# A change to a kernel

A Trainium2 kernel in Tile. Each change is traced through the code before it is run; then its result is given, and at the end why.

## The inputs

From the reference program:

~~~python
D_MODEL = 1024
BATCH = 1
SEQ = 1024
DEPTH = 1
PLE_DIM = 256
LRU_WIDTH = D_MODEL
LRU_BLOCKS = 8
LRU_BLOCK = LRU_WIDTH // LRU_BLOCKS
CONV_WIDTH = 4
LRU_C = 8.0
GLA_HEADS = 4
GLA_DK = D_MODEL // 2 // GLA_HEADS
GLA_DV = D_MODEL // GLA_HEADS
GLA_GATE_RANK = 16
GLA_TAU = 16.0
GLA_CHUNK = 64
PEER_HEADS = 8
PEER_KEYS = 128
PEER_EXPERTS = PEER_KEYS * PEER_KEYS
PEER_TOPK = 16
PEER_QDIM = 128
PEER_HALF = PEER_QDIM // 2
PEER_TOKEN_BLOCK = 128
DN_ALPHA = (2.0 * DEPTH) ** 0.25
DN_BETA = (8.0 * DEPTH) ** -0.25
LN_EPS = 1e-5
RMS_EPS = 1e-6
IN_SPLITS = (LRU_WIDTH, LRU_WIDTH, GLA_HEADS * GLA_DK, GLA_HEADS * GLA_DK,
             GLA_HEADS * GLA_DV, GLA_HEADS * GLA_DV, GLA_GATE_RANK, D_MODEL, D_MODEL)
IN_WIDTH = sum(IN_SPLITS)
kernel_name = "hawk_gla_peer_deepnorm_hybrid"
_first_inputs = setup_inputs
~~~

The reference program's inputs, by name, type and shape:

~~~text
x: float32 [1, 1024, 1024]
p: float32 [1, 1, 1024, 256]
w_in: float32 [1, 1024, 7184]
conv_w: float32 [1, 4, 1024]
conv_b: float32 [1, 1024]
lru_wr: float32 [1, 8, 128, 128]
lru_br: float32 [1, 8, 128]
lru_wi: float32 [1, 8, 128, 128]
lru_bi: float32 [1, 8, 128]
lru_lambda: float32 [1, 1024]
gla_wf2: float32 [1, 16, 512]
gla_bf: float32 [1, 512]
gla_norm_g: float32 [1, 1024]
w_out: float32 [1, 1024, 1024]
ln1_g: float32 [1, 1024]
ln1_b: float32 [1, 1024]
peer_wq: float32 [1, 1024, 1024]
peer_subkeys: float32 [1, 8, 2, 128, 64]
peer_u: float32 [1, 16384, 1024]
peer_v: float32 [1, 16384, 1024]
ple_gate_w: float32 [1, 1024, 1024]
ple_proj_w: float32 [1, 256, 1024]
ln2_g: float32 [1, 1024]
ln2_b: float32 [1, 1024]
~~~

## The kernel

This version passes the check below. Parts that the changes do not touch are left out, as marked.

~~~python
from contextlib import ExitStack
import concourse.bass as bass
import concourse.tile as tile
from concourse import mybir
from concourse.masks import make_identity
from concourse._compat import with_exitstack
F32 = mybir.dt.float32
F32R = mybir.dt.float32r
BF16 = mybir.dt.bfloat16
I32 = mybir.dt.int32
U32 = mybir.dt.uint32
AF = mybir.ActivationFunctionType
ALU = mybir.AluOpType
AX = mybir.AxisListType
PSUM = bass.MemoryType.PSUM
P = 128
T = 1024
D = 1024
KD = D // P
HT = 512
UT = 256
NH = T // HT
TT = HT // P
HEADS = 8
TOPK = 16
NSEL = HEADS * TOPK
KEYS = 128
ALPHA = 2.0 ** 0.25
LN_EPS = 1e-5
RMS_EPS = 1e-6
# ... lines 31 to 36 stand in the diff
    nc = tc.nc
# ... lines 38 to 54 stand in the diff
    g_d = dram.tile([KEYS // 8, P, HT // 16, 8, 16], F32, name="g_d")
    sc_d = dram.tile([T // P, P, HEADS, 2 * KEYS], F32, name="sc_d")
    def pz(name):
        return ps.tile([P, 512], F32, name=name, tag="pz", bufs=3)
    ident = const.tile([P, P], F32, name="ident")
    make_identity(nc, ident)
    ones = mconst.tile([P, 1], F32, name="ones")
    nc.vector.memset(ones, 1.0)
    zeros_bf = mconst.tile([P, P], BF16, name="zeros_bf")
    nc.vector.memset(zeros_bf, 0.0)
    def load(name, src, shape):
        t = mconst.tile(shape, F32, name=name)
        nc.sync.dma_start(t, src)
        return t
    conv_w = load("conv_w", a["conv_w"], [P, 8, 4])
    conv_b = load("conv_b", a["conv_b"], [P, 8])
# ... lines 71 to 73 left out
    gla_bf = load("gla_bf", a["gla_bf"], [P, 4])
    gla_g = load("gla_norm_g", a["gla_norm_g"], [P, 8])
    wf2 = load("gla_wf2", a["gla_wf2"], [16, 512])
    wfl = load("w_flow", a["w_flow"], [P, KD, 16])
    subk = load("subkeys", a["subkeys"], [P, HEADS, KEYS])
    nc.vector.tensor_scalar(gla_g, gla_g, 0.5, None, op0=ALU.mult)
    def row_bcast(t, src):
        nc.sync.dma_start(t, bass.AP(tensor=src.tensor, offset=src.offset, ap=[[0, P], [1, D]]))
# ... lines 82 to 88 stand in the diff
    j32i = mconst.tile([P, 1], I32, name="j32i")
    nc.vector.tensor_single_scalar(j32i, jcol, 31, op=ALU.bitwise_and)
    irow = mconst.tile([P, 32], I32, name="irow")
    nc.gpsimd.iota(irow, pattern=[[1, 32]], base=0, channel_multiplier=0)
    lmask = mconst.tile([P, 6, 32], F32, name="lmask")
    jsh = mconst.tile([P, 1], I32, name="jsh")
    ish = mconst.tile([P, 32], I32, name="ish")
    jf = mconst.tile([P, 1], F32, name="jf")
    i_f = mconst.tile([P, 32], F32, name="i_f")
    for n, s in enumerate((16, 8, 4, 2, 1)):
        sh = s.bit_length() - 1
        nc.vector.tensor_single_scalar(jsh, j32i, sh, op=ALU.logical_shift_right)
# ... lines 101 to 115 left out
    c4 = mconst.tile([P, 8], F32, name="c4")
# ... lines 117 to 120 left out
    nc.scalar.activation(e0, e0, AF.Exp, scale=-1.0)
    nc.vector.tensor_scalar(e1, e0, 2.0, None, op0=ALU.add)
    nc.vector.reciprocal(e1, e1)
    nc.vector.tensor_mul(e0, e0, e1)
    nc.vector.tensor_mul(e1, e0, e0)
    nc.vector.memset(e2, 1.0 / 17.0)
    for n in (15, 13, 11, 9, 7, 5, 3, 1):
        nc.vector.tensor_mul(e2, e2, e1)
        nc.vector.tensor_scalar(e2, e2, 1.0 / n, None, op0=ALU.add)
    nc.vector.scalar_tensor_tensor(e2, e2, 2.0, e0, op0=ALU.mult, op1=ALU.mult)
# ... lines 131 to 140 stand in the diff
    def mm3(o, wh, wl, xh, xl, first, last):
        nc.tensor.matmul(o, wh, xh, start=first, stop=False)
        nc.tensor.matmul(o, wh, xl, start=False, stop=False)
        nc.tensor.matmul(o, wl, xh, start=False, stop=last)
    def weights(src, name, shape):
        raw = wpool.tile(shape, F32, name=f"raw_{name}", tag="wraw")
        nc.sync.dma_start(raw, src)
        h = wpool.tile(shape, F32R, name=f"wh_{name}", tag="wh")
        l = wpool.tile(shape, F32R, name=f"wl_{name}", tag="wl")
        split(h, l, raw)
        return h, l
    def matT(src, X, name):
        wh, wl = weights(src, name, [P, KD, P])
# ... lines 154 to 160 stand in the diff
        kk = kd // n
        W = [weights(src[:, j * kk:(j + 1) * kk], name, [P, kk, 256]) for j in range(n)]
        for c in range(TT):
# ... lines 164 to 172 stand in the diff
    nc.vector.memset(h_last, 0.0)
    S = []
    for h in range(4):
        s_t = mconst.tile([P, 256], F32, name=f"S{h}")
        nc.vector.memset(s_t, 0.0)
        S.append(s_t)
    def lru_block(hf, n, X, m):
        zx = lru.tile([P, 3 + HT], F32, name="zx")
# ... lines 181 to 225 stand in the diff
        split(wh, wl, wfl)
        o = pz("pfl")
        for k in range(KD):
            mm3(o[:16], wh[:, k], wl[:, k], X[0][:, k], X[1][:, k], k == 0, k == KD - 1)
        fl = gla.tile([16, HT], F32, name="fl")
        nc.scalar.activation(fl, o[:16], AF.Copy)
        return fl
    def gla_head(hf, h, X, fl, m):
        o = pz("pf")
        nc.tensor.matmul(o, wf2[:, h * P:(h + 1) * P], fl, start=True, stop=True)
# ... lines 236 to 249 stand in the diff
        o = matT(a["w_z"][20 + h], X, "zk")
        k_ = gla.tile([P, HT], F32, name="k_")
        nc.scalar.activation(k_, o, AF.Copy)
# ... lines 253 to 266 stand in the diff
        pb = pz("pb")
        for c in range(TT):
            nc.tensor.matmul(pb[:, c * P:(c + 1) * P], rn[:, c:c + 1].to_broadcast([P, P]), ident, start=True, stop=True)
# ... lines 270 to 275 stand in the diff
            tr = gla.tile([P, HT], F32, name="tr")
            nc.scalar.activation(tr, o, AF.Tanh, scale=0.5)
            nc.vector.scalar_tensor_tensor(tr, tr, 1.0, o, op0=ALU.add, op1=ALU.mult)
            nc.vector.tensor_mul(oT[:, e], oT[:, e], tr)
            o = matT(a["w_z"][48 + n], X, "gb")
            tb = gla.tile([P, HT], F32, name="tb", tag="tr")
# ... lines 282 to 309 stand in the diff
            else:
                nc.vector.tensor_mul(Qv[:, :, 0, :], Qv[:, :, 0, :], Pv[:, :, 1, s - 1:s].to_broadcast([P, nb, s]))
            nc.vector.tensor_mul(Pv[:, :, 1, :], Pv[:, :, 1, :], Pv[:, :, 0, s - 1:s].to_broadcast([P, nb, s]))
# ... lines 313 to 323 stand in the diff
            nc.tensor.matmul(A[0:64, 64:128], ks[64][:, c, :], qs[64][:, c, :], start=False, stop=False,
                             skip_group_check=True)
            for b in range(2):
                nc.tensor.matmul(A[64 * b:64 * b + 32, 64 * b + 32:64 * b + 64], ks[32][:, 2 * c + b, :],
                                 qs[32][:, 2 * c + b, :], start=False, stop=b == 1, skip_group_check=True)
            for n, s in enumerate((16, 8, 4, 2, 1, 0)):
                kk = ks[s] if s else k_
                qq = qs[s] if s else q
                for b in range(4):
                    bs = slice(c * P + 32 * b, c * P + 32 * b + 32)
                    nc.tensor.matmul(B[32 * b:32 * b + 32, n, :], kk[:, bs], qq[:, bs], start=True, stop=True,
                                     skip_group_check=True)
            Bm = gla.tile([P, 6, 32], F32, name="Bm")
            nc.vector.tensor_mul(Bm, B, lmask)
            Dg = gla.tile([P, 32], F32, name="Dg")
            nc.vector.tensor_reduce(Dg, Bm.rearrange("p l i -> p i l"), axis=AX.X, op=ALU.add)
            AT = gla.tile([P, 4, 32], F32, name="AT", bufs=2)
# ... lines 341 to 363 stand in the diff
        return h, l
    def mixer(hf):
        X = act_split("x")
        for k in range(KD):
            raw = wpool.tile([P, HT], F32, name="xraw", tag="wraw")
            nc.sync.dma_start(raw, a["xT"][:, k, hf * HT:(hf + 1) * HT])
            split(X[0][:, k], X[1][:, k], raw)
# ... lines 371 to 379 stand in the diff
    def layer_norm(y, o, g, b, w):
        st = small.tile([P, 2, 6], F32, name=f"st{w}")
        for j in range(2):
            nc.vector.bn_stats(st[:, j], y[:, j * 512:(j + 1) * 512])
        mv = small.tile([P, 2], F32, name=f"mv{w}")
        nc.vector.bn_aggr(mv, st)
        rs = small.tile([P, 1], F32, name=f"rs{w}")
        nc.scalar.activation(rs, mv[:, 1:2], AF.Sqrt, bias=eps_l)
        nc.vector.reciprocal(rs, rs)
        nc.vector.tensor_scalar(o, y, mv[:, 0:1], rs, op0=ALU.subtract, op1=ALU.mult)
        nc.vector.tensor_mul(o, o, g)
        nc.vector.tensor_add(o, o, b)
    def post(hf, m):
        M = act_split("m")
        for k in range(KD):
            nc.scalar.activation(M[0][:, k], m[:, k], AF.Copy, scale=0.5)
            nc.vector.scalar_tensor_tensor(M[1][:, k], m[:, k], 0.5, M[0][:, k], op0=ALU.mult, op1=ALU.subtract)
        y = gla.tile([P, TT, D], F32, name="y", tag="m")
        for c in range(TT):
            t0 = hf * HT + c * P
            nc.sync.dma_start(y[:, c], a["x"][t0:t0 + P])
        for j in range(4):
# ... lines 402 to 408 stand in the diff
        for c in range(TT):
            layer_norm(y[:, c], y[:, c], ln1_g, ln1_b, 1)
            nc.sync.dma_start(x1_d[hf * TT + c], y[:, c])
            for k4 in range(2):
                o = pz("pt")
                for k in range(4):
                    kk = 4 * k4 + k
                    nc.tensor.transpose(o[:, k * P:(k + 1) * P], y[:, c, kk * P:(kk + 1) * P], ident)
                ov = o.rearrange("p (k t) -> p k t", k=4)
                split(X[0][:, 4 * k4:4 * k4 + 4, c * P:(c + 1) * P], X[1][:, 4 * k4:4 * k4 + 4, c * P:(c + 1) * P], ov)
        if tap:
            tap(f"x1_{hf}", y)
        for h in range(HEADS):
# ... lines 422 to 424 left out
            sc = gla.tile([P, TT, 256], F32, name="sc_st", tag="v")
            o = [pz(f"psc{hp}") for hp in range(2)]
            for c in range(TT):
                ts = slice(c * P, (c + 1) * P)
                for hp in range(2):
                    pp = slice(64 * hp, 64 * hp + 64)
                    nc.tensor.matmul(o[hp][:, ts], qh[pp, ts], subk[pp, h], start=True, stop=True)
            for hp in range(2):
                nc.scalar.activation(sc[:, :, hp * KEYS:(hp + 1) * KEYS], o[hp].rearrange("p (c k) -> p c k", c=TT), AF.Copy)
            for c in range(TT):
                nc.sync.dma_start(sc_d[hf * TT + c, :, h], sc[:, c])
        E = []
        for k in range(2):
# ... lines 438 to 528 stand in the diff
        for s in range(NSEL):
            ug = gath.tile([P, D], F32, name="ug", tag="rows")
# ... lines 531 to 562 stand in the diff
        bt = gath.tile([P, D], F32, name="bt", tag="rows")
        nc.sync.dma_start(bt, base_d[ti])
        for e in range(2):
            es = slice(e * 512, (e + 1) * 512)
            nc.vector.scalar_tensor_tensor(bt[:, es], bt[:, es], 0.5, ffn[:, es], op0=ALU.mult, op1=ALU.add)
        layer_norm(bt, bt, ln2_g, ln2_b, 2)
        nc.sync.dma_start(out[ti * P:(ti + 1) * P], bt)
    def dense_gates(R, g_p, hps):
        for tb in range(HT // 16):
            T3 = R[tb * 16 // P]
            gs = g_p.tile([P, KEYS, 16], F32, name="gst", tag="g")
            for q in range(4):
                o = hps.tile([P, 4, KEYS], F32, name="pg", tag="h")
                for r in range(4):
                    t = (tb * 16 + q * 4 + r) % P
                    oj = g_p.tile([P, P], F32, name="oj", bufs=4)
                    nc.vector.tensor_scalar(oj, iota128, T3[:, 1, t:t + 1], None, op0=ALU.is_equal)
                    oi = g_p.tile([P, P], F32, name="oi", bufs=4)
                    nc.vector.tensor_scalar(oi, iota128, T3[:, 0, t:t + 1], T3[:, 2, t:t + 1], op0=ALU.is_equal,
# ... lines 582 to 587 stand in the diff
        with ExitStack() as dctx:
            g_p = dctx.enter_context(tc.tile_pool(name="g_p", bufs=2))
            d_p = dctx.enter_context(tc.tile_pool(name="d_p", bufs=3))
            hps = dctx.enter_context(tc.tile_pool(name="hps", bufs=2, space=PSUM))
            vps = dctx.enter_context(tc.tile_pool(name="vps", bufs=4, space=PSUM))
            acc = [d_p.tile([P, D], F32, name=f"acc{c}", bufs=1) for c in range(TT)]
            dense_gates(R, g_p, hps)
# ... lines 595 to 602 left out
            def load_g(g):
                G = []
# ... lines 605 to 609 left out
            def hidden(g, i, G):
                o = hps.tile([P, HT], F32, name="ph", tag="h")
                for n in range(2):
                    uh, ul = split_d(a["uT"][8 * g + i, :, 4 * n:4 * n + 4], "u", [P, 4, P])
                    for k in range(4):
                        mm3(o, uh[:, k], ul[:, k], X[0][:, 4 * n + k], X[1][:, 4 * n + k], n + k == 0, n * k == 3)
                w = d_p.tile([P, HT], F32, name="w", bufs=2)
                nc.scalar.activation(w, o, AF.Gelu)
                for q in range(2):
                    wq = w[:, 256 * q:256 * q + 256].rearrange("p (b t) -> p b t", t=16)
                    nc.vector.tensor_mul(wq, wq, G[q][:, :, i])
# ... lines 621 to 626 stand in the diff
                o = [vps.tile([P, 512], F32, name=f"pv{c}", tag="v") for c in range(TT)]
                for i in range(8):
                    r = (8 * g + i) * P
                    vh, vl = split_d(a["peer_v"][r:r + P, es], "v", [P, 512])
# ... lines 631 to 636 stand in the diff
                    else:
                        nc.vector.tensor_add(acc[c][:, es], acc[c][:, es], o[c])
            G = load_g(0)
            W = [hidden(0, i, G) for i in range(8)]
            for g in range(NG):
                value(g, W, 0)
                Wn = []
                if g + 1 < NG:
                    G = load_g(g + 1)
                    Wn += [hidden(g + 1, i, G) for i in range(RING - 8)]
                value(g, W, 1)
# ... lines 648 to 664 stand in the diff
        return np.ascontiguousarray(x)
    def cols(w, n):
        k = w.shape[0] // P
        return c(w.reshape(k, P, n, w.shape[1] // n).transpose(2, 1, 0, 3))
    g = {n: np.asarray(v) for n, v in i.items()}
    w = g["w_in"][0]
    o = {}
    o["xT"] = c(g["x"][0].T.reshape(KD, P, T).transpose(1, 0, 2))
    o["x"] = c(g["x"][0])
    o["w_z"] = cols(np.concatenate([w[:, :5120], w[:, 5136:]], axis=1), 56)
    o["w_flow"] = c(w[:, 5120:5136].reshape(KD, P, 16).transpose(1, 0, 2))
    o["conv_w"] = c(g["conv_w"][0].reshape(4, 8, P).transpose(2, 1, 0))
    for n in ("conv_b", "lru_br", "lru_bi", "lru_lambda", "gla_norm_g"):
# ... lines 678 to 685 stand in the diff
    o["ple_proj_w"] = cols(g["ple_proj_w"][0], 4)
    o["peer_wq"] = cols(g["peer_wq"][0], 8)
    for n in ("ln1_g", "ln1_b", "ln2_g", "ln2_b"):
        o[n] = c(g[n][0])
    o["subkeys"] = c(g["peer_subkeys"][0].transpose(1, 3, 0, 2).reshape(P, HEADS, KEYS))
    o["pT"] = c(g["p"][0, 0].T.reshape(2, P, T).transpose(1, 0, 2))
    o["uT"] = c(g["peer_u"][0].reshape(KEYS, KEYS, KD, P).transpose(0, 3, 2, 1))
# ... lines 693 to 711 left out
~~~

## The check

Each version is built for the chip and then run in the instruction-level simulator with its race detector on. The run must end, and the outputs must be finite and agree with the reference within bounds. A version can fail by a data race, a semaphore race, a deadlock, NaN or inf, wrong values, a read of memory that it has not written, or a refusal by the build. The simulator fills memory that was never written with NaN and refuses most reads of bytes that still belong to an earlier tile. Tile gives a tile its slot at its first write; tiles of one tag take their slots in the order in which the code first writes them, while other ready work may be reordered; a deadlock over slots is found when the kernel is built. The race detector takes semaphore waits and drains, with what follows from them, as order. Queue order serves between TensorE's matmuls and transposes, except in the row-tile case below; on another engine it does not order a compute instruction's write after an earlier compute instruction's read, whatever the distance. It also counts as data races, when nothing orders them, two engines on one PSUM bank and 32-partition quadrant, reads included; two matmuls from different row tiles of one tiling mode into one bank and quadrant; and two Pool instructions in which different Q7 cores both read or both write the same 16 partitions, the cores being counted from each operand's start partition. A wait on an engine's compute instruction covers its earlier compute instructions. Most reads of SBUF or PSUM bytes last written under another tensor's name are refused, padding included.

## Change 1, to the kernel above

~~~diff
--- before.py
+++ after.py
@@ -31,6 +31,8 @@
 NEG = -3.0e38
 ROWS = 6
 RING = 10
+RATE = (0.75, 0.5, 0.65)
+ORDER = "GABGAGAGBGAGBGBGG"
 LEVELS = (1, 2, 4, 8, 16, 32, 64)
 @with_exitstack
 def kernel_body(ctx: ExitStack, tc: tile.TileContext, a: dict, out: bass.AP, tap=None):
@@ -38,17 +40,18 @@
     const = ctx.enter_context(tc.tile_pool(name="const", bufs=1))
     acts = ctx.enter_context(tc.tile_pool(name="acts", bufs=1))
     peer = ctx.enter_context(tc.tile_pool(name="peer", bufs=1))
-    keep = ctx.enter_context(tc.tile_pool(name="keep", bufs=4))
+    keep = ctx.enter_context(tc.tile_pool(name="keep", bufs=3))
+    rt = ctx.enter_context(tc.tile_pool(name="rt", bufs=1))
     small = ctx.enter_context(tc.tile_pool(name="small", bufs=2))
     gath = ctx.enter_context(tc.tile_pool(name="gath", bufs=ROWS))
     ps_f = ctx.enter_context(tc.tile_pool(name="ps_f", bufs=1, space=PSUM))
     dram = ctx.enter_context(tc.tile_pool(name="dram", bufs=1, space=bass.MemoryType.DRAM))
     mctx = ctx.enter_context(ExitStack())
+    lru = mctx.enter_context(tc.tile_pool(name="lru", bufs=2))
+    gla = mctx.enter_context(tc.tile_pool(name="gla", bufs=1))
+    wpool = mctx.enter_context(tc.tile_pool(name="wpool", bufs=2))
     mconst = mctx.enter_context(tc.tile_pool(name="mconst", bufs=1))
-    wpool = mctx.enter_context(tc.tile_pool(name="wpool", bufs=2))
-    lru = mctx.enter_context(tc.tile_pool(name="lru", bufs=1))
-    gla = mctx.enter_context(tc.tile_pool(name="gla", bufs=1))
-    rt = mctx.enter_context(tc.tile_pool(name="rt", bufs=1))
+    psg = mctx.enter_context(tc.tile_pool(name="psg", bufs=1, space=PSUM))
     ps = mctx.enter_context(tc.tile_pool(name="ps", bufs=1, space=PSUM))
     x1_d = dram.tile([T // P, P, D], F32, name="x1_d")
     base_d = dram.tile([T // P, P, D], F32, name="base_d")
@@ -82,7 +85,7 @@
         return t
     iota128 = const.tile([P, P], F32, name="iota128")
     nc.gpsimd.iota(iota128, pattern=[[1, P]], base=0, channel_multiplier=0, allow_small_or_imprecise_dtypes=True)
-    iota16 = mconst.tile([P, TOPK], F32, name="iota16")
+    iota16 = const.tile([P, TOPK], F32, name="iota16")
     nc.gpsimd.iota(iota16, pattern=[[1, TOPK]], base=0, channel_multiplier=0, allow_small_or_imprecise_dtypes=True)
     jcol = mconst.tile([P, 1], I32, name="jcol")
     nc.gpsimd.iota(jcol, pattern=[[0, 1]], base=0, channel_multiplier=1)
@@ -131,10 +134,36 @@
     nc.vector.tensor_scalar(c4, lam, -1.0, 0.0, op0=ALU.mult, op1=ALU.max)
     nc.vector.tensor_add(c4, c4, e2)
     nc.vector.tensor_scalar(c4, c4, 4.0, None, op0=ALU.mult)
+    nz = mconst.tile([P, 8], F32, name="nz")
+    nc.vector.tensor_scalar(nz, c4, -2.0, None, op0=ALU.mult)
+    half = mconst.tile([P, 1], F32, name="half")
+    nc.vector.memset(half, 0.5)
+    minus1 = mconst.tile([P, 1], F32, name="minus1")
+    nc.vector.memset(minus1, -1.0)
+    ngla_bf = mconst.tile([P, 4], F32, name="ngla_bf")
+    nc.vector.tensor_scalar(ngla_bf, gla_bf, -1.0, None, op0=ALU.mult)
+    QS, KS = {}, {}
+    for lv in (1, 2, 4, 8, 16):
+        QS[lv] = mconst.tile([P, UT], F32, name=f"qs{lv}")
+        nc.gpsimd.memset(QS[lv], 0.0)
+        if lv > 1:
+            KS[lv] = mconst.tile([P, UT], F32, name=f"ks{lv}")
+            nc.gpsimd.memset(KS[lv], 0.0)
     eps_r = mconst.tile([P, 1], F32, name="eps_r")
     nc.vector.memset(eps_r, RMS_EPS)
     eps_l = const.tile([P, 1], F32, name="eps_l")
     nc.vector.memset(eps_l, LN_EPS)
+    flow = {"it": None, "credit": 0.0, "rate": 0.0}
+    def pump(t):
+        if flow["it"] is None:
+            return
+        flow["credit"] += t * flow["rate"]
+        while flow["credit"] > 0:
+            try:
+                flow["credit"] -= next(flow["it"])
+            except StopIteration:
+                flow["it"] = None
+                return
     def split(h, l, src):
         nc.scalar.activation(h, src, AF.Copy)
         nc.vector.tensor_tensor(l, src, h, op=ALU.subtract)
@@ -154,7 +183,10 @@
         o = pz(f"p{name}")
         for k in range(KD):
             mm3(o, wh[:, k], wl[:, k], X[0][:, k], X[1][:, k], k == 0, k == KD - 1)
+        pump(5.2)
         return o
+    def rows(X):
+        return [[x[:, k] for k in range(KD)] for x in X]
     def mat(src, X, name, kd, done):
         o = [pz(f"p{name}{c}").rearrange("p (c e) -> p c e", c=2) for c in range(TT // 2)]
         n = max(kd // 4, 1)
@@ -164,9 +196,10 @@
             ts = slice(c * P, (c + 1) * P)
             for k in range(kd):
                 wh, wl = W[k // kk]
-                mm3(o[c // 2][:, c % 2], X[0][:, k, ts], X[1][:, k, ts], wh[:, k % kk], wl[:, k % kk],
+                mm3(o[c // 2][:, c % 2], X[0][k][:, ts], X[1][k][:, ts], wh[:, k % kk], wl[:, k % kk],
                     k == 0, k == kd - 1)
             done(c, o[c // 2][:, c % 2])
+            pump(0.33 * kd)
     conv_tail = mconst.tile([P, 8, 3], F32, name="conv_tail")
     nc.vector.memset(conv_tail, 0.0)
     h_last = mconst.tile([P, 8], F32, name="h_last")
@@ -181,45 +214,50 @@
         nc.vector.tensor_copy(zx[:, :3], conv_tail[:, n])
         o = matT(a["w_z"][n], X, "zx")
         nc.scalar.activation(zx[:, 3:], o, AF.Copy)
+        ua = lru.tile([P, HT], F32, name="ua")
+        nc.scalar.activation(ua, o, AF.Identity, bias=conv_b[:, n:n + 1], scale=conv_w[:, n, 3:4])
         if hf + 1 < NH:
             nc.vector.tensor_copy(conv_tail[:, n], zx[:, HT:HT + 3])
-        wr = lru.tile([P, P], F32, name="wr", bufs=2)
-        wi = lru.tile([P, P], F32, name="wi", bufs=2)
-        nc.sync.dma_start(wr, a["lru_wr"][n])
-        nc.sync.dma_start(wi, a["lru_wi"][n])
-        ua = lru.tile([P, HT], F32, name="ua")
-        nc.vector.tensor_scalar(ua, zx[:, 3:], conv_w[:, n, 3:4], conv_b[:, n:n + 1], op0=ALU.mult, op1=ALU.add)
+        wri = lru.tile([P, 2, P], F32, name="wri")
+        nc.sync.dma_start(wri, a["lru_wri"][n])
         for j in (2, 1, 0):
             nc.vector.scalar_tensor_tensor(ua, zx[:, j:j + HT], conv_w[:, n, j:j + 1], ua, op0=ALU.mult, op1=ALU.add)
+        yield
         pr = pz("pr")
-        nc.tensor.matmul(pr, wr, ua, start=True, stop=True)
+        nc.tensor.matmul(pr, wri[:, 0], ua, start=True, stop=True)
         pi = pz("pi")
-        nc.tensor.matmul(pi, wi, ua, start=True, stop=True)
+        nc.tensor.matmul(pi, wri[:, 1], ua, start=True, stop=True)
+        pump(1.7)
         r = lru.tile([P, HT], F32, name="r")
         nc.scalar.activation(r, pr, AF.Sigmoid, bias=lru_br[:, n:n + 1])
         iu = lru.tile([P, HT], F32, name="iu")
         nc.scalar.activation(iu, pi, AF.Sigmoid, bias=lru_bi[:, n:n + 1])
         nc.vector.tensor_mul(iu, iu, ua)
+        c0 = lru.tile([P, HT], F32, name="c0", tag="gy")
+        nc.scalar.activation(c0, r, AF.Exp, scale=nz[:, n:n + 1])
         nc.scalar.activation(r, r, AF.Tanh, scale=c4[:, n:n + 1])
+        nc.scalar.activation(c0, c0, AF.Identity, bias=half, scale=0.5)
         c = lru.tile([P, HT], F32, name="c")
-        nc.vector.tensor_scalar(c, r, 1.0, None, op0=ALU.add)
-        nc.vector.reciprocal(c, c)
+        nc.vector.scalar_tensor_tensor(c, r, 1.0, c0, op0=ALU.add, op1=ALU.mult)
+        nc.vector.scalar_tensor_tensor(c, c, 2.0, c0, op0=ALU.subtract, op1=ALU.mult)
         nc.scalar.activation(r, r, AF.Sqrt)
-        nc.vector.scalar_tensor_tensor(iu, iu, 2.0, c, op0=ALU.mult, op1=ALU.mult)
+        nc.vector.scalar_tensor_tensor(iu, iu, -2.0, c, op0=ALU.mult, op1=ALU.mult)
         nc.vector.tensor_mul(iu, iu, r)
-        nc.vector.tensor_scalar(c, c, 2.0, -1.0, op0=ALU.mult, op1=ALU.add)
-        h = lru.tile([P, HT], F32, name="h")
-        nc.vector.tensor_tensor_scan(h, c, iu, h_last[:, n:n + 1], op0=ALU.mult, op1=ALU.add)
+        nc.scalar.activation(c, c, AF.Identity, bias=minus1, scale=-2.0)
+        nc.vector.tensor_tensor_scan(iu, c, iu, h_last[:, n:n + 1], op0=ALU.mult, op1=ALU.add)
         if hf + 1 < NH:
-            nc.vector.tensor_copy(h_last[:, n:n + 1], h[:, HT - 1:HT])
+            nc.vector.tensor_copy(h_last[:, n:n + 1], iu[:, HT - 1:HT])
+        yield
         o = matT(a["w_z"][8 + n], X, "zy")
         gy = lru.tile([P, HT], F32, name="gy")
         nc.scalar.activation(gy, o, AF.Gelu)
-        nc.vector.tensor_mul(h, h, gy)
+        nc.vector.tensor_mul(iu, iu, gy)
+        yield
         o = matT(a["w_z"][40 + n], X, "ga")
         tg = lru.tile([P, HT], F32, name="tg", tag="gy")
         nc.scalar.activation(tg, o, AF.Tanh, scale=0.5)
-        nc.vector.scalar_tensor_tensor(m[:, n], tg, 1.0, h, op0=ALU.add, op1=ALU.mult)
+        nc.vector.scalar_tensor_tensor(m[:, n], tg, 1.0, iu, op0=ALU.add, op1=ALU.mult)
+        yield
     def gla_flow(X):
         wh = gla.tile([P, KD, 16], F32R, name="wfh")
         wl = gla.tile([P, KD, 16], F32R, name="wfl_")
@@ -236,14 +274,17 @@
         al = gla.tile([P, HT], F32, name="al")
         ab = gla.tile([P, HT], F32, name="ab")
         nc.scalar.activation(ab, o, AF.Abs, bias=gla_bf[:, h:h + 1])
-        nc.vector.tensor_scalar(al, o, gla_bf[:, h:h + 1], 0.0, op0=ALU.add, op1=ALU.min)
+        nc.scalar.activation(al, o, AF.Relu, bias=ngla_bf[:, h:h + 1], scale=-1.0)
         nc.scalar.activation(ab, ab, AF.Exp, scale=-1.0)
         nc.scalar.activation(ab, ab, AF.Ln, bias=1.0)
-        nc.vector.tensor_sub(al, al, ab)
-        nc.scalar.activation(al, al, AF.Tanh, scale=1.0 / 32.0)
-        nc.vector.tensor_scalar(al, al, -1.0, 1.0, op0=ALU.mult, op1=ALU.add)
-        nc.vector.reciprocal(al, al)
-        nc.vector.tensor_scalar(al, al, 2.0, -1.0, op0=ALU.mult, op1=ALU.add)
+        nc.vector.tensor_add(al, al, ab)
+        c0 = gla.tile([P, HT], F32, name="c0", tag="tr")
+        nc.scalar.activation(c0, al, AF.Exp, scale=-1.0 / 16.0)
+        nc.scalar.activation(al, al, AF.Tanh, scale=-1.0 / 32.0)
+        nc.scalar.activation(c0, c0, AF.Identity, bias=half, scale=0.5)
+        nc.vector.scalar_tensor_tensor(al, al, 1.0, c0, op0=ALU.subtract, op1=ALU.mult)
+        nc.vector.scalar_tensor_tensor(al, al, 2.0, c0, op0=ALU.add, op1=ALU.mult)
+        nc.scalar.activation(al, al, AF.Identity, bias=minus1, scale=2.0)
         o = matT(a["w_z"][16 + h], X, "zq")
         q_ = gla.tile([P, HT], F32, name="q_")
         nc.scalar.activation(q_, o, AF.Copy, scale=128.0 ** -0.5)
@@ -253,14 +294,21 @@
         v = gla.tile([P, TT, 256], F32, name="v")
         def v_done(c, o):
             nc.scalar.activation(v[:, c], o, AF.Copy)
-        mat(a["w_v"][h], X, "zv", KD, v_done)
+        mat(a["w_v"][h], rows(X), "zv", KD, v_done)
+        yield
         oT = gla.tile([P, 2, HT], F32, name="oT")
-        pn = pz("pn")
         for u in range(HT // UT):
-            gla_unit(hf, h, u, al[:, u * UT:(u + 1) * UT], q_[:, u * UT:(u + 1) * UT], k_[:, u * UT:(u + 1) * UT],
-                     v[:, u * UT // P:(u + 1) * UT // P], oT[:, :, u * UT:(u + 1) * UT], pn)
+            yield from gla_unit(hf, h, u, al[:, u * UT:(u + 1) * UT], q_[:, u * UT:(u + 1) * UT],
+                                k_[:, u * UT:(u + 1) * UT], v[:, u * UT // P:(u + 1) * UT // P],
+                                oT[:, :, u * UT:(u + 1) * UT])
         if tap and hf == 0:
             tap(f"oT{h}", oT)
+        sq = gla.tile([P, 2, HT], F32, name="sq", tag="v")
+        nc.scalar.activation(sq, oT, AF.Square)
+        pn = pz("pn")
+        for g in range(TT):
+            for e in range(2):
+                nc.tensor.matmul(pn[:, g:g + 1], sq[:, e, g * P:(g + 1) * P], ones, start=e == 0, stop=e == 1)
         rn = gla.tile([P, TT], F32, name="rn")
         nc.scalar.activation(rn, pn[:, :TT], AF.Sqrt, bias=eps_r, scale=1.0 / 256.0)
         nc.vector.reciprocal(rn, rn)
@@ -270,6 +318,7 @@
         for e in range(2):
             n = 2 * h + e
             nc.vector.scalar_tensor_tensor(oT[:, e], oT[:, e], gla_g[:, n:n + 1], pb, op0=ALU.mult, op1=ALU.mult)
+        yield
         for e in range(2):
             n = 2 * h + e
             o = matT(a["w_z"][32 + n], X, "gr")
@@ -282,28 +331,27 @@
             nc.scalar.activation(tb, o, AF.Tanh, scale=0.5)
             nc.vector.scalar_tensor_tensor(oT[:, e], tb, 1.0, oT[:, e], op0=ALU.add, op1=ALU.mult)
             nc.vector.tensor_add(m[:, n], m[:, n], oT[:, e])
-    def gla_unit(hf, h, u, Pd, q, k_, v, oT, pn):
+        yield
+    def gla_unit(hf, h, u, Pd, q, k_, v, oT):
         qs, ks = {}, {}
         Qd = gla.tile([P, UT], F32, name="Qd")
         for s in LEVELS:
             nb = UT // (2 * s)
             Pv = Pd.rearrange("p (n two s) -> p n two s", two=2, s=s)
             Qv = Qd.rearrange("p (n two s) -> p n two s", two=2, s=s)
+            qv = q.rearrange("p (n two s) -> p n two s", two=2, s=s)
+            kv = k_.rearrange("p (n two s) -> p n two s", two=2, s=s)
             if s <= 16:
-                qs[s] = gla.tile([P, UT], F32, name=f"qs{s}")
-                nc.vector.tensor_mul(qs[s], q, Pd)
-                if s == 1:
-                    ks[s] = k_
-                else:
-                    ks[s] = gla.tile([P, UT], F32, name=f"ks{s}")
-                    nc.vector.tensor_mul(ks[s], k_, Qd)
+                qs[s] = QS[s]
+                ks[s] = KS[s] if s > 1 else k_
+                qo = qs[s].rearrange("p (n two s) -> p n two s", two=2, s=s)[:, :, 1, :]
+                ko = ks[s].rearrange("p (n two s) -> p n two s", two=2, s=s)[:, :, 0, :]
             else:
-                qs[s] = gla.tile([P, nb, s], F32, name=f"qs{s}")
-                ks[s] = gla.tile([P, nb, s], F32, name=f"ks{s}")
-                qv = q.rearrange("p (n two s) -> p n two s", two=2, s=s)
-                kv = k_.rearrange("p (n two s) -> p n two s", two=2, s=s)
-                nc.vector.tensor_mul(qs[s], qv[:, :, 1, :], Pv[:, :, 1, :])
-                nc.vector.tensor_mul(ks[s], kv[:, :, 0, :], Qv[:, :, 0, :])
+                qo = qs[s] = gla.tile([P, nb, s], F32, name=f"qs{s}")
+                ko = ks[s] = gla.tile([P, nb, s], F32, name=f"ks{s}")
+            nc.vector.tensor_mul(qo, qv[:, :, 1, :], Pv[:, :, 1, :])
+            if s > 1:
+                nc.vector.tensor_mul(ko, kv[:, :, 0, :], Qv[:, :, 0, :])
             if s == 1:
                 nc.vector.tensor_copy(Qv[:, :, 0, :], Pv[:, :, 1, :])
                 nc.vector.memset(Qv[:, :, 1, :], 1.0)
@@ -313,11 +361,11 @@
         qP = gla.tile([P, UT], F32, name="qP")
         nc.vector.tensor_mul(qP, q, Pd)
         nc.vector.tensor_mul(Qd, k_, Qd)
-        sq = gla.tile([P, 2, UT], F32, name="sq", tag="ab")
+        yield
         for c in range(UT // P):
             cs = slice(c * P, (c + 1) * P)
             g = u * (UT // P) + c
-            pA = ps.tile([P, 320], F32, name="pA", tag="pA")
+            pA = psg.tile([P, 320], F32, name="pA")
             A = pA[:, :P]
             B = pA[:, P:].rearrange("p (l i) -> p l i", i=32)
             nc.tensor.matmul(A, zeros_bf, zeros_bf, start=True, stop=False, skip_group_check=True)
@@ -341,23 +389,22 @@
             nc.vector.tensor_tensor(AT, Dg[:, None, :].to_broadcast([P, 4, 32]),
                                     bmask[:, :, None].to_broadcast([P, 4, 32]), op=ALU.mult)
             nc.vector.tensor_add(AT, AT, A.rearrange("p (b i) -> p b i", b=4))
-            po = ps.tile([P, 2, P], F32, name="po", tag="po")
+            po = psg.tile([P, 2, P], F32, name="po")
             for e in range(2):
                 es = slice(e * P, (e + 1) * P)
                 nc.tensor.matmul(po[:, e], S[h][:, es], qP[:, cs], start=True, stop=False)
                 nc.tensor.matmul(po[:, e], v[:, c, es], AT, start=False, stop=True)
             nc.scalar.activation(oT[:, :, cs], po, AF.Copy)
-            nc.scalar.activation(sq[:, :, cs], po, AF.Square)
-            for e in range(2):
-                nc.tensor.matmul(pn[:, g:g + 1], sq[:, e, cs], ones, start=e == 0, stop=e == 1, skip_group_check=True)
             if hf + 1 < NH or g + 1 < TT:
-                pk = ps.tile([P, 384], F32, name="pk", tag="pk")
+                pk = psg.tile([P, 384], F32, name="pk")
                 nc.tensor.transpose(pk[:, :P], Qd[:, cs], ident)
                 kT = gla.tile([P, P], F32, name="kT", bufs=2)
                 nc.scalar.activation(kT, pk[:, :P], AF.Copy)
                 nc.tensor.matmul(pk[:, P:], kT, v[:, c, :], start=True, stop=True)
                 nc.vector.scalar_tensor_tensor(S[h], S[h], Pd[:, (c + 1) * P - 1:(c + 1) * P], pk[:, P:],
                                                op0=ALU.mult, op1=ALU.add)
+            pump(2.5)
+            yield
     def act_split(name):
         h = acts.tile([P, KD, HT], F32R, name=f"{name}h", tag="acth")
         l = acts.tile([P, KD, HT], F32R, name=f"{name}l", tag="actl")
@@ -371,9 +418,13 @@
         m = gla.tile([P, KD, HT], F32, name="m")
         fl = gla_flow(X)
         for h in range(4):
-            lru_block(hf, 2 * h, X, m)
-            lru_block(hf, 2 * h + 1, X, m)
-            gla_head(hf, h, X, fl, m)
+            A = lru_block(hf, 2 * h, X, m)
+            B = lru_block(hf, 2 * h + 1, X, m)
+            G = gla_head(hf, h, X, fl, m)
+            for x in ORDER:
+                next({"A": A, "B": B, "G": G}[x])
+            for x in (A, B, G):
+                assert next(x, None) is None
         if tap:
             tap(f"m{hf}", m)
         return m
@@ -402,7 +453,7 @@
             js = slice(j * 256, (j + 1) * 256)
             def mix_done(c, o):
                 nc.vector.scalar_tensor_tensor(y[:, c, js], y[:, c, js], ALPHA, o, op0=ALU.mult, op1=ALU.add)
-            mat(a["w_out"][j], M, "mix", KD, mix_done)
+            mat(a["w_out"][j], rows(M), "mix", KD, mix_done)
         X = act_split("x1")
         ln1_g = row_bcast(gla.tile([P, D], F32, name="ln1_g", tag="v"), a["ln1_g"])
         ln1_b = row_bcast(gla.tile([P, D], F32, name="ln1_b", tag="oT"), a["ln1_b"])
@@ -438,91 +489,122 @@
             raw = wpool.tile([P, HT], F32, name="eraw", tag="wraw")
             nc.sync.dma_start(raw, a["pT"][:, k, hf * HT:(hf + 1) * HT])
             E.append(raw)
-        Eh = lru.tile([P, 2, HT], F32R, name="Eh", tag="h")
-        El = lru.tile([P, 2, HT], F32R, name="El", tag="c")
+        Eh = [gla.tile([P, HT], F32R, name=f"Eh{k}", tag=t) for k, t in ((0, "al"), (1, "ab"))]
+        El = [gla.tile([P, HT], F32R, name=f"El{k}", tag=t) for k, t in ((0, "q_"), (1, "k_"))]
         for k in range(2):
-            split(Eh[:, k], El[:, k], E[k])
+            split(Eh[k], El[k], E[k])
+        R = []
         for j in range(4):
             js = slice(j * 256, (j + 1) * 256)
+            if hf:
+                drain(route(hf * TT + j, True, R))
             tg = gla.tile([P, TT, 256], F32, name="tge", tag="oT")
             def gate_done(c, o):
                 nc.scalar.activation(tg[:, c], o, AF.Tanh, scale=0.5)
-            mat(a["ple_gate_w"][j], X, "plg", KD, gate_done)
+            mat(a["ple_gate_w"][j], rows(X), "plg", KD, gate_done)
             def proj_done(c, o):
                 nc.vector.scalar_tensor_tensor(tg[:, c], tg[:, c], 1.0, o, op0=ALU.add, op1=ALU.mult)
                 nc.vector.scalar_tensor_tensor(tg[:, c], y[:, c, js], 2.0 * ALPHA, tg[:, c], op0=ALU.mult, op1=ALU.add)
                 nc.sync.dma_start(base_d[hf * TT + c, :, js], tg[:, c])
             mat(a["ple_proj_w"][j], (Eh, El), "plp", 2, proj_done)
-        return X
+        return X, R
+    def drain(it):
+        for _ in it:
+            pass
     HG = 4
-    def route(ti, dense):
-        gate = keep.tile([P, NSEL], F32, name="gate")
-        keys = rt.tile([P, 2, NSEL], F32, name="keys")
+    def route(ti, dense, R):
+        gate = rt.tile([P, NSEL], F32, name="gate_d", tag="w") if dense else keep.tile([P, NSEL], F32, name="gate")
+        v16 = rt.tile([P, 2 * HEADS, TOPK], F32, name="v16")
+        i16 = rt.tile([P, 2 * HEADS, TOPK], U32, name="i16")
         for g in range(HEADS // HG):
             sc = rt.tile([P, 2 * HG, KEYS], F32, name="sc")
             nc.sync.dma_start(sc, sc_d[ti, :, g * HG:(g + 1) * HG].rearrange("p h (two k) -> p (h two) k", two=2))
-            v16 = rt.tile([P, 2 * HG, TOPK], F32, name="v16")
-            i16 = rt.tile([P, 2 * HG, TOPK], U32, name="i16")
-            for n in range(2 * HG):
-                nc.vector.max(v16[:, n, 0:8], sc[:, n])
-                nc.vector.max_index(i16[:, n, 0:8], v16[:, n, 0:8], sc[:, n])
-                nc.vector.match_replace(sc[:, n], v16[:, n, 0:8], sc[:, n], NEG)
-                nc.vector.max(v16[:, n, 8:16], sc[:, n])
-                nc.vector.max_index(i16[:, n, 8:16], v16[:, n, 8:16], sc[:, n])
-            i16f = rt.tile([P, 2 * HG, TOPK], F32, name="i16f")
-            nc.vector.tensor_copy(i16f, i16)
-            v2 = v16.rearrange("p (h two) k -> p h two k", two=2)
-            i2 = i16f.rearrange("p (h two) k -> p h two k", two=2)
-            cand = rt.tile([P, HG, TOPK, TOPK], F32, name="cand", tag="sc")
-            bs = rt.tile([P, HG, TOPK], F32, name="bs")
-            bp = rt.tile([P, HG, TOPK], U32, name="bp")
-            B4 = [P, HG, TOPK, TOPK]
-            nc.vector.tensor_tensor(cand, v2[:, :, 0, :, None].to_broadcast(B4),
-                                    v2[:, :, 1, None, :].to_broadcast(B4), op=ALU.add)
-            for h in range(HG):
-                cf = cand[:, h].rearrange("p i j -> p (i j)")
-                nc.vector.max(bs[:, h, 0:8], cf)
-                nc.vector.max_index(bp[:, h, 0:8], bs[:, h, 0:8], cf)
-                nc.vector.match_replace(cf, bs[:, h, 0:8], cf, NEG)
-                nc.vector.max(bs[:, h, 8:16], cf)
-                nc.vector.max_index(bp[:, h, 8:16], bs[:, h, 8:16], cf)
-            rk = rt.tile([P, 2, HG, TOPK], U32, name="rk")
-            nc.vector.tensor_single_scalar(rk[:, 0], bp, 4, op=ALU.logical_shift_right)
-            nc.vector.tensor_single_scalar(rk[:, 1], bp, 15, op=ALU.bitwise_and)
-            gs = slice(g * HG * TOPK, (g + 1) * HG * TOPK)
-            rkf = rt.tile([P, 2, HG, TOPK], F32, name="rkf")
-            nc.vector.tensor_copy(rkf, rk)
+            for m in range(2 * HG):
+                n = 2 * HG * g + m
+                nc.vector.max(v16[:, n, 0:8], sc[:, m])
+                nc.vector.max_index(i16[:, n, 0:8], v16[:, n, 0:8], sc[:, m])
+                nc.vector.match_replace(sc[:, m], v16[:, n, 0:8], sc[:, m], NEG)
+                nc.vector.max(v16[:, n, 8:16], sc[:, m])
+                nc.vector.max_index(i16[:, n, 8:16], v16[:, n, 8:16], sc[:, m])
+                yield 1.0
+        i16f = rt.tile([P, 2 * HEADS, TOPK], F32, name="i16f")
+        nc.vector.tensor_copy(i16f, i16)
+        v2 = v16.rearrange("p (h two) k -> p h two k", two=2)
+        i2 = i16f.rearrange("p (h two) k -> p h two k", two=2)
+        cand = rt.tile([P, HEADS, 80], F32, name="cand", tag="sc")
+        nc.vector.tensor_tensor(cand[:, :, 0:16], v2[:, :, 1, :], v2[:, :, 0, 0:1].to_broadcast([P, HEADS, 16]), op=ALU.add)
+        nc.vector.tensor_tensor(cand[:, :, 16:72].rearrange("p h (i j) -> p h i j", j=8),
+                                v2[:, :, 0, 1:8, None].to_broadcast([P, HEADS, 7, 8]),
+                                v2[:, :, 1, None, 0:8].to_broadcast([P, HEADS, 7, 8]), op=ALU.add)
+        nc.vector.tensor_tensor(cand[:, :, 72:80], v2[:, :, 0, 8:16], v2[:, :, 1, 0:1].to_broadcast([P, HEADS, 8]), op=ALU.add)
+        yield 1.0
+        bs = rt.tile([P, HEADS, TOPK], F32, name="bs")
+        bp = rt.tile([P, HEADS, TOPK], U32, name="bp")
+        for h in range(HEADS):
+            cf = cand[:, h]
+            nc.vector.max(bs[:, h, 0:8], cf)
+            nc.vector.max_index(bp[:, h, 0:8], bs[:, h, 0:8], cf)
+            nc.vector.match_replace(cf, bs[:, h, 0:8], cf, NEG)
+            nc.vector.max(bs[:, h, 8:16], cf)
+            nc.vector.max_index(bp[:, h, 8:16], bs[:, h, 8:16], cf)
+            yield 0.7
+        rk = rt.tile([P, 2, NSEL], U32, name="rk")
+        bpf = bp.rearrange("p h k -> p (h k)")
+        nc.vector.tensor_single_scalar(rk[:, 0], bpf, 3, op=ALU.logical_shift_right)
+        nc.vector.tensor_single_scalar(rk[:, 1], bpf, 7, op=ALU.bitwise_and)
+        rkf = rt.tile([P, 2, NSEL], F32, name="rkf")
+        nc.vector.tensor_copy(rkf, rk)
+        w = rt.tile([P, NSEL], F32, name="w", tag="w2")
+        e8 = rt.tile([P, NSEL], F32, name="e8")
+        nc.vector.tensor_copy(w, bpf)
+        nc.vector.tensor_scalar(w, w, -72.0, 0.0, op0=ALU.add, op1=ALU.max)
+        nc.vector.tensor_scalar(e8, rkf[:, 0], 1.0, 8.0, op0=ALU.is_equal, op1=ALU.mult)
+        nc.vector.tensor_add(rkf[:, 1], rkf[:, 1], e8)
+        nc.vector.tensor_sub(rkf[:, 1], rkf[:, 1], w)
+        nc.vector.tensor_scalar(rkf[:, 0], rkf[:, 0], -1.0, 0.0, op0=ALU.add, op1=ALU.max)
+        nc.vector.tensor_add(rkf[:, 0], rkf[:, 0], w)
+        yield 1.5
+        keys = rt.tile([P, 2, NSEL], F32, name="keys", tag="rk")
+        B4 = [P, HG, TOPK, TOPK]
+        for g in range(HEADS // HG):
+            hs = slice(g * HG, (g + 1) * HG)
             for p in range(2):
-                nc.vector.tensor_tensor(cand, rkf[:, p, :, :, None].to_broadcast(B4),
+                rv = rkf[:, p].rearrange("p (h k) -> p h k", k=TOPK)[:, hs]
+                eq = rt.tile(B4, F32, name="eq", tag="sc")
+                nc.vector.tensor_tensor(eq, rv[:, :, :, None].to_broadcast(B4),
                                         iota16[:, None, None, :].to_broadcast(B4), op=ALU.is_equal)
-                nc.vector.tensor_tensor(cand, cand, i2[:, :, p, None, :].to_broadcast(B4), op=ALU.mult)
-                nc.vector.tensor_reduce(keys[:, p, gs].rearrange("p (h k) -> p h k", h=HG), cand, axis=AX.X, op=ALU.add)
-            gv = gate[:, gs].rearrange("p (h k) -> p h k", h=HG)
-            nc.vector.tensor_tensor(gv, bs, bs[:, :, 0:1].to_broadcast([P, HG, TOPK]), op=ALU.subtract)
-            nc.scalar.activation(gv, gv, AF.Exp)
-            sm = rt.tile([P, HG], F32, name="sm")
-            nc.vector.tensor_reduce(sm, gv, axis=AX.X, op=ALU.add)
-            nc.vector.reciprocal(sm, sm)
-            nc.vector.tensor_tensor(gv, gv, sm[:, :, None].to_broadcast([P, HG, TOPK]), op=ALU.mult)
-        o = pz("pidx")
+                nc.vector.tensor_tensor(eq, eq, i2[:, hs, p, None, :].to_broadcast(B4), op=ALU.mult)
+                nc.vector.tensor_reduce(keys[:, p].rearrange("p (h k) -> p h k", k=TOPK)[:, hs], eq, axis=AX.X, op=ALU.add)
+                yield 3.4
+        gv = gate.rearrange("p (h k) -> p h k", h=HEADS)
+        nc.vector.tensor_tensor(gv, bs, bs[:, :, 0:1].to_broadcast([P, HEADS, TOPK]), op=ALU.subtract)
+        nc.scalar.activation(gv, gv, AF.Exp)
+        sm = rt.tile([P, HEADS], F32, name="sm")
+        nc.vector.tensor_reduce(sm, gv, axis=AX.X, op=ALU.add)
+        nc.vector.reciprocal(sm, sm)
+        nc.vector.tensor_tensor(gv, gv, sm[:, :, None].to_broadcast([P, HEADS, TOPK]), op=ALU.mult)
         if dense:
+            o = pz("pidx")
             T3 = acts.tile([P, 3, P], F32, name="T3", bufs=TT)
             for n, x in enumerate((keys[:, 0], keys[:, 1], gate)):
                 nc.tensor.transpose(o[:, n * P:(n + 1) * P], x, ident)
             nc.scalar.activation(T3, o[:, :3 * P].rearrange("p (n t) -> p n t", n=3), AF.Copy)
-            return T3
-        idf = rt.tile([P, NSEL], F32, name="idf")
+            R.append(T3)
+            return
+        idf = rt.tile([P, NSEL], F32, name="idf", tag="e8")
         nc.vector.scalar_tensor_tensor(idf, keys[:, 0], float(KEYS), keys[:, 1], op0=ALU.mult, op1=ALU.add)
         idx = keep.tile([P, NSEL], I32, name="idx")
         nc.vector.tensor_copy(idx, idf)
+        o = ps_f.tile([P, D], F32, name="pidx", tag="ffn")
         nc.tensor.transpose(o[:, :P], idf, ident)
         idxT = keep.tile([P, P], I32, name="idxT")
         nc.vector.tensor_copy(idxT, o[:, :P])
         if tap:
             tap(f"idx{ti}", idx)
             tap(f"gate{ti}", gate)
-        return idx, idxT, gate
-    def gather_tile(ti, idx, idxT, gate):
+        R.append((idx, idxT, gate))
+        yield 1.0
+    def gather_u(ti, idx, idxT, gate, H):
         x1 = peer.tile([P, D], F32, name="x1g")
         nc.sync.dma_start(x1, x1_d[ti])
         hid = small.tile([P, NSEL], F32, name="hid")
@@ -531,32 +613,60 @@
             nc.gpsimd.indirect_dma_start(out=ug, out_offset=None, in_=a["peer_u"],
                                          in_offset=bass.IndirectOffsetOnAxis(ap=idx[:, s:s + 1], axis=0))
             nc.vector.scalar_tensor_tensor(ug, ug, 1.0, x1, op0=ALU.mult, op1=ALU.mult, accum_out=hid[:, s:s + 1])
+            yield 1.46
         if tap:
             tap(f"hid{ti}", hid)
         nc.scalar.activation(hid, hid, AF.Gelu)
         nc.vector.tensor_mul(hid, hid, gate)
+        H.append(hid)
+    def gather_v(ti, idx, idxT, gate, H):
         ffn = ps_f.tile([P, D], F32, name="ffn")
-        nc.tensor.transpose(ffn[:, :P], hid, ident)
+        nc.tensor.transpose(ffn[:, :P], H[0], ident)
         pw = small.tile([P, P], F32, name="pw")
         nc.scalar.activation(pw, ffn[:, :P], AF.Copy)
-        R = 8
-        for ph in range(32 // R):
-            w32 = peer.tile([P, 4, R, 32], F32, name="w32")
-            nc.gpsimd.memset(w32, 0.0)
+        N = 4
+        for ph in range(32 // N):
+            w32 = peer.tile([P, 4, N, 32], F32, name="w32", bufs=2)
+            nc.vector.memset(w32, 0.0)
             for c in range(4):
-                dst = w32[:, c].rearrange("p r e -> p (r e)")[:, ph * R:ph * R + (R - 1) * 33 + 1:33]
-                nc.vector.tensor_copy(dst, pw[:, 32 * c + ph * R:32 * c + ph * R + R])
-            for r in range(R):
+                dst = w32[:, c].rearrange("p r e -> p (r e)")[:, ph * N:ph * N + (N - 1) * 33 + 1:33]
+                nc.vector.tensor_copy(dst, pw[:, 32 * c + ph * N:32 * c + ph * N + N])
+            for r in range(N):
                 for c in range(4):
-                    t = 32 * c + ph * R + r
+                    t = 32 * c + ph * N + r
                     vg = gath.tile([P, D], F32, name="vg", tag="rows")
                     nc.gpsimd.indirect_dma_start(out=vg, out_offset=None, in_=a["peer_v"],
                                                  in_offset=bass.IndirectOffsetOnAxis(ap=idxT[:, t:t + 1], axis=0))
                     for e in range(2):
                         nc.tensor.matmul(ffn[32 * c:32 * c + 32, e * 512:(e + 1) * 512], w32[:, c, r],
                                          vg[:, e * 512:(e + 1) * 512], start=ph == 0 and r == 0,
-                                         stop=ph == 32 // R - 1 and r == R - 1, skip_group_check=True)
+                                         stop=ph == 32 // N - 1 and r == N - 1, skip_group_check=True)
+                    yield 1.46
         finish(ti, ffn)
+    def weave(*its):
+        its = list(its)
+        while its:
+            for it in list(its):
+                x = next(it, None)
+                if x is None:
+                    its.remove(it)
+                else:
+                    yield x
+    def chain(*its):
+        for it in its:
+            yield from it
+    def gathers(n):
+        R, H = [], [[] for _ in range(n)]
+        yield from route(0, False, R)
+        for c in range(n + 1):
+            its = []
+            if c < n:
+                its.append(gather_u(c, *R[c], H[c]))
+            if c + 1 < n:
+                its.append(route(c + 1, False, R))
+            if c > 0:
+                its.append(gather_v(c - 1, *R[c - 1], H[c - 1]))
+            yield from weave(*its)
     def finish(ti, ffn):
         ln2_g = row_bcast(gath.tile([P, D], F32, name="ln2_g", tag="rows"), a["ln2_g"])
         ln2_b = row_bcast(gath.tile([P, D], F32, name="ln2_b", tag="rows"), a["ln2_b"])
@@ -582,6 +692,7 @@
                                             op1=ALU.mult)
                     nc.tensor.matmul(o[:, r], oj, oi, start=True, stop=True)
                 nc.scalar.activation(gs[:, :, 4 * q:4 * q + 4].rearrange("p i t -> p t i"), o, AF.Copy)
+                pump(0.9)
             nc.sync.dma_start(g_d[:, :, tb].rearrange("g j i t -> j g (i t)"),
                               gs.rearrange("p (g i) t -> p g (i t)", i=8))
     def dense(X, R):
@@ -621,6 +732,7 @@
                 wh = d_p.tile([P, HT], F32R, name="wdh", bufs=RING)
                 wl = d_p.tile([P, HT], F32R, name="wdl", bufs=RING)
                 split(wh, wl, w)
+                pump(5.2)
                 return wh, wl
             def value(g, W, e):
                 es = slice(e * 512, (e + 1) * 512)
@@ -631,6 +743,7 @@
                     for c in range(TT):
                         ts = slice(c * P, (c + 1) * P)
                         mm3(o[c], W[i][0][:, ts], W[i][1][:, ts], vh, vl, i == 0, i == 7)
+                    pump(2.6)
                 for c in range(TT):
                     if g == 0:
                         nc.vector.tensor_copy(acc[c][:, es], o[c])
@@ -648,17 +761,21 @@
                 if g + 1 < NG:
                     Wn += [hidden(g + 1, i, G) for i in range(RING - 8, 8)]
                 W = Wn
+            if flow["it"] is not None:
+                drain(flow["it"])
             for c in range(TT):
                 finish(TT + c, acc[c])
     m = mixer(0)
     post(0, m)
-    R = [route(c, False) for c in range(TT)]
-    for c in range(TT):
-        gather_tile(c, *R[c])
+    flow["it"] = gathers(TT)
+    for _ in range(24):
+        next(flow["it"])
+    flow["rate"] = RATE[0]
     m = mixer(1)
-    X = post(1, m)
-    R = [route(TT + c, True) for c in range(TT)]
+    flow["rate"] = RATE[1]
+    X, R = post(1, m)
     mctx.close()
+    flow["rate"] = RATE[2]
     dense(X, R)
 def layouts(np, i):
     def c(x):
@@ -678,8 +795,7 @@
         o[n] = c(g[n][0].reshape(8, P).T)
     o["gla_bf"] = c(g["gla_bf"][0].reshape(4, P).T)
     o["gla_wf2"] = c(g["gla_wf2"][0])
-    o["lru_wr"] = c(g["lru_wr"][0])
-    o["lru_wi"] = c(g["lru_wi"][0])
+    o["lru_wri"] = c(np.stack([g["lru_wr"][0], g["lru_wi"][0]], axis=2))
     o["w_v"] = cols(w[:, 3072:4096], 4)
     o["w_out"] = cols(g["w_out"][0], 4)
     o["ple_gate_w"] = cols(g["ple_gate_w"][0], 4)
~~~

### Trace

1. Hunks, in order.
 - `RATE`, `ORDER` added. `keep` goes from 4 to 3 buffers. `rt` (bufs=1) moves to the outer context, and `lru` gets 2 buffers. `psg` is a new PSUM pool. `iota16` moves to `const`.
 - `nz`, `half`, `minus1`, `ngla_bf`, `QS`, `KS` added, with `flow` and `pump`.
 - `matT` and `mat` call `pump`; `mat` takes row lists.
 - `lru_block` and `gla_head` become generators. The reciprocals become an Exp plus one correction step, and `c0` takes tags `gy` and `tr`.
 - `gla_unit` writes halves of `QS`/`KS`; `sq` takes tag `v`; `pA`, `po`, `pk` come from `psg`.
 - `mixer` steps A, B and G by `ORDER`.
 - `post`: `Eh`/`El` take gla tags, and `drain(route(hf * TT + j, True, R))` sits inside its loop.
 - `route` becomes a generator with 80 candidates per head. `pidx` takes tag `ffn` on the sparse path, `keys` takes `rk`, `idf` takes `e8`, `cand` and `eq` take `sc`.
 - `gather_u`, `gather_v`, `weave`, `gathers` added; dense code pumps and drains; `lru_wri` layout added.

2. PSUM banks. `ps_f` has one tag `ffn` of [P,1024] fp32, 2 banks. `psg` has `pA`, `po`, `pk`, 3 banks. `pz` has 3. The total is 8. After `mctx.close()`, 2 + `hps` 2 + `vps` 4 is also 8. That fits.

3. `ORDER`. G occurs at places 1, 4, 6, 8, 10, 12, 14, 16, 17: 9 times; A and B occur 4 times each. `gla_head` yields 1 after v, 2 × (1 + 2) in the units, 1 after `pb` and 1 at the end: 9. `lru_block` yields 4. `assert next(x, None) is None` holds.

4. LRU algebra. With t = tanh(x) and a = exp(-2x), (1+t)(1+a) = 2. `c0` = 0.5(1+a), so the first product p is about 1 and `c` = (p-2)·c0, about -1/(1+t). The factor -2 gives 2/(1+t), and -2c-1 gives a. The signs agree. In GLA, `al` is positive softplus, tanh gets scale -1/32, (t-1)·c0 is about -1, and adding 2 then multiplying by c0 gives 1/(1-t). With scale 2 and bias -1 that is a.

5. Are the never-written halves of `QS` and `KS` read by the matmuls? `nc.gpsimd.memset(QS[lv], 0.0)` fills them under the same name, and the units write only the used halves. `KS[1]` is absent, but `ks[s] = KS[s] if s > 1 else k_` never asks for it.

6. Candidate decoding. For bp 0–15, row 0, and `e8` adds 8 where bp>>3 is 1, so columns are 0–15. For bp 16–71, bp>>3 is 2–8, so rows are 1–7 and columns 0–7. For bp 72–79, bp>>3 is 9, minus 1 is 8, plus w 0–7 gives rows 8–15 and column (bp&7)-w = 0. Any pair with (i+1)(j+1) ≤ 16 is in this set. The values are right.

7. `pidx` on tag `ffn` while `gather_v(c-1)` still holds `ffn`: is that a cycle? The order is ffn(c-1), pidx(c+1), ffn(c). ffn(c-1) is released by `finish`, which needs rows slots held by `ug` of tile c and `vg` of tile c-1. These read `idx` of tile c and `idxT` of tile c-1, not idxT(c+1). TensorE work on ffn(c-1) can go ahead of the waiting transpose. This pair has no cycle. With `keep` at 3, c-1, c and c+1 are live: exactly three.

8. `rt` has one slot per tag and now serves two users: the suspended `gathers` generator and the dense route drained in `post(1)`. Is a sparse route ever half done at that drain? Count the flow. `route` yields 16 × 1.0, then 1.0, 8 × 0.7, 1.5, 4 × 3.4, 1.0: 31 yields costing 38.7. The 24 initial `next` calls leave 7 yields of route(0): 0.7 + 1.5 + 13.6 + 1.0 = 16.8. Weave c=0 costs 128 × 1.46 + 38.7 = 225.6. So route(2), in weave c=1, starts at credit about 242.4. Each round costs about 1.46 + 1.0 + 1.46 while it is in its first 16 yields, and the whole route costs 38.7 + 31 × 2.92, so it ends at about 371.6.

9. Credit supplied. Per h in `mixer(1)` there are six `matT` in the two LRU blocks and six in `gla_head` (zq, zk, gr ×2, gb ×2): 12 × 5.2 = 62.4. Adding 2 × 1.7, `mat` v 4 × 2.64 = 10.56 and 4 chunks × 2.5 gives 86.4. Four heads at rate 0.75 give about 259. In `post(1)`, four `w_out` mats add 42.2 × 0.5 = 21, so about 280. The head loop's projection lines are left out; if each of 8 calls `matT`, they add 20.8, so about 301. Either total lies between 242.4 and 371.6.

10. So at `if hf: drain(route(hf * TT + j, True, R))` with j=0, route(2) is suspended about 10 to 15 yields in, inside its g=1 loop. It has written part of its `v16` and `i16`. Its last readers of `v16`, the writes of `cand`, are emitted only by later pumps, after the whole dense route.

11. Follow the slots. The dense route first loads its `sc`. The old `sc` is released once route(2)'s remaining `max` steps run, and those can run early as ready work. Dense `sc` then takes the slot. Its first `nc.vector.max(v16[:, n, 0:8], sc[:, m])` is the first write of dense `v16`, which needs route(2)'s `v16` slot. That slot is free only after route(2)'s `cand` adds have read it. `cand` of route(2) has tag `sc`, and its first write comes after dense `sc` in code order, so it needs the dense `sc` slot. Dense `sc` is freed only by the `max` steps that wait for `v16`. The circle is dense `v16` → route(2) `cand` → dense `sc` → dense `v16`.

12. Can reordering break it? Tiles of one tag are first written in code order, so route(2)'s `cand` cannot pass dense `sc`. Both tags have one buffer. Later j add only 6.6 credit each, so route(2) stays suspended through all four drains. An offset of a few yields changes nothing, since the window is 129 wide.

13. Remaining places. `sq` on `v` follows the last read of `v`. `gate_d` has tag `w` and `w` has `w2`, so they are distinct. `Eh`/`El` reuse tags whose earlier tiles are last used before them. The SBUF total cannot be formed from the printed lines.

14. Weighing. The arithmetic changes and PSUM budget hold. The slot cycle in `rt` is certain from the printed pump counts and would be met while the kernel is built, before any simulated value. The forecast is a deadlock over slots.

Verdict before the run: it deadlocks (chance of passing: 6 in 100).

### Result

The version deadlocked.

~~~text
DeadlockException: Deadlock detected!
Tile v16_11365 (needed by I-11369, InstMax from kernel.py::524) is waiting for a slot of tag 'v16' (without tag= or offset=, a tile's tag is its name) of pool 'rt' (bufs=1); all of that tag's slots are held by v16_10003.
Tile wh_plp_11682 (needed by I-11684, InstActivation from kernel.py::168) is waiting for a slot of tag 'wh' of pool 'wpool' (bufs=2); all of that tag's slots are held by wh_plg_11547, wh_plg_11553.
Tile raw_plg_11927 (needed by I-11928, InstDMACopy from kernel.py::176) is waiting for a slot of tag 'wraw' of pool 'wpool' (bufs=2); all of that tag's slots are held by raw_plg_11921, raw_plp_11680.
Tile sc_11409 (needed by I-11410, InstDMACopy from kernel.py::521) is waiting for a slot of tag 'sc' (without tag= or offset=, a tile's tag is its name) of pool 'rt' (bufs=1); all of that tag's slots are held by sc_11367.
Tile w32_22390 (needed by I-22391, InstMemset from kernel.py::630) is waiting for a slot of tag 'w32' (without tag= or offset=, a tile's tag is its name) of pool 'peer' (bufs=2); all of that tag's slots are held by w32_20207, w32_21278.
Tile x1g_26929 (needed by I-26930, InstDMACopy from kernel.py::609) is waiting for a slot of tag 'x1g' (without tag= or offset=, a tile's tag is its name) of pool 'peer' (bufs=1); all of that tag's slots are held by x1g_20167.
If the tiles on a line above must be live at the same time, raise bufs= for their tag or give some of them another tag.
  line 824, in kernel: with _tile.TileContext(nc) as tc:
~~~

## Trying a fix

Steps 8 to 12 found it: v16_11365 is the dense route's tile, v16_10003 that of the suspended sparse route, and the rt slot of tag v16 is single; sc_11409 waits behind sc_11367. The repair tried here emits the rest of a started sparse route before drain starts a dense one.

~~~diff
--- before.py
+++ after.py
@@ -154,5 +154,5 @@
     eps_l = const.tile([P, 1], F32, name="eps_l")
     nc.vector.memset(eps_l, LN_EPS)
-    flow = {"it": None, "credit": 0.0, "rate": 0.0}
+    flow = {"it": None, "credit": 0.0, "rate": 0.0, "routing": False}
     def pump(t):
         if flow["it"] is None:
@@ -498,4 +498,6 @@
             js = slice(j * 256, (j + 1) * 256)
             if hf:
+                while flow["routing"]:
+                    flow["credit"] -= next(flow["it"])
                 drain(route(hf * TT + j, True, R))
             tg = gla.tile([P, TT, 256], F32, name="tge", tag="oT")
@@ -514,4 +516,5 @@
     HG = 4
     def route(ti, dense, R):
+        flow["routing"] = True
         gate = rt.tile([P, NSEL], F32, name="gate_d", tag="w") if dense else keep.tile([P, NSEL], F32, name="gate")
         v16 = rt.tile([P, 2 * HEADS, TOPK], F32, name="v16")
@@ -591,4 +594,5 @@
             nc.scalar.activation(T3, o[:, :3 * P].rearrange("p (n t) -> p n t", n=3), AF.Copy)
             R.append(T3)
+            flow["routing"] = False
             return
         idf = rt.tile([P, NSEL], F32, name="idf", tag="e8")
@@ -604,4 +608,5 @@
             tap(f"gate{ti}", gate)
         R.append((idx, idxT, gate))
+        flow["routing"] = False
         yield 1.0
     def gather_u(ti, idx, idxT, gate, H):
~~~

Every rt reader of the sparse route is now emitted before the dense route writes, so the v16 and sc circle opens. No space is added, and the overdrawn credit only delays later pumps. Dense e8 now waits for idf, whose transpose into pidx waits for ffn of tile 0; that tile's gathers need nothing dense if base_d is tracked by region. A race or wrong value hidden so far is the main remaining risk. Chance of passing: 66 in 100.

The patched version passed the check.

The pass confirms that finishing the started sparse route first cures the fault for the check; the patched version was not run on a chip. The guard gives up the spreading of that route's remaining steps, and of the gather steps woven with them, over later `pump` calls, and makes the dense `e8` wait for tile 0's gathers through `idf` and `pidx`. The tracking of `base_d` by region was not tested alone. The code shows no second place that traces a route past the generator.

## Why change 1 failed

The deciding rule is Tile's slot order, borne out by the message: tiles of one tag are first written in code order, so with `bufs=1` a suspended route's later `cand` stands behind the `sc` of a dense route traced in between. Before the change each `route` call was traced whole, as a plain function, so no route stood between another's `v16` and its readers.

On a chip. The build stops while the instructions are being ordered, so no program exists and nothing reaches a chip.

The trace in hindsight. Steps 8 to 12 decided it, and the message bears out their cycle. Recounted: 16.8 + 186.88 + 38.7 = 242.4 to start route(2), about 280 to 301 supplied, 371.6 to finish it. That the suspended route is route(2) rests on this count, since the message names no route.

The upper total, 301, rested on left-out projection lines in step 9, but both totals fall inside the window. The deadlock left the doubts on values and `ffn` order open. The patched version keeps those lines and passed.

To carry over. When a generator advanced by a credit counter shares tags with code traced straight through, count where the generator is suspended at each such point. Then check whether the straight code needs the slot of a tile that the generator still holds, and whether a reader of that tile, traced later, needs a slot that the straight code takes first.
